# Attention head outputs transposed by VectorE 32x32 blocks and a DRAM round trip instead of TensorE, with rescheduled waits

A Trainium2 kernel in raw Bass, reviewed for correctness before it was run.

## The reference

~~~python
import math
import jax, jax.numpy as jnp
from jax import lax
import numpy as np
D_MODEL = 2048
BATCH = 1
SEQ = 256
DEPTH = 1
MLA_HEADS = 8
MLA_NOPE = 128
MLA_ROPE = 64
MLA_V = 128
KV_RANK = 512
ROPE_THETA = 10000.0
MLA_WIDTH = MLA_HEADS * MLA_V
DIFF_HEADS = 8
DIFF_QK = 64
DIFF_V = 2 * DIFF_QK
DIFF_WIDTH = DIFF_HEADS * DIFF_V
Q_BLOCK = 128
EPS = 1e-6
NEG_INF = -1e30
SPLITS = (
    MLA_HEADS * (MLA_NOPE + MLA_ROPE),
    KV_RANK,
    MLA_ROPE,
    DIFF_HEADS * 2 * DIFF_QK,
    DIFF_HEADS * 2 * DIFF_QK,
    DIFF_WIDTH,
    MLA_WIDTH,
    DIFF_WIDTH,
    D_MODEL,
    D_MODEL,
)
IN_WIDTH = sum(SPLITS)
kernel_name = "hybrid_mla_diffattn_gated_block"
def rms_norm(x, g):
    xf = x.astype(jnp.float32)
    y = xf * lax.rsqrt(jnp.mean(xf * xf, axis=-1, keepdims=True) + EPS)
    return (y * g.astype(jnp.float32)).astype(x.dtype)
def rope(x, pos):
    half = x.shape[-1] // 2
    inv = ROPE_THETA ** (-jnp.arange(half, dtype=jnp.float32) / half)
    ang = pos.astype(jnp.float32)[..., None] * inv
    cos = jnp.cos(ang)[:, :, None, :]
    sin = jnp.sin(ang)[:, :, None, :]
    x1 = x[..., :half].astype(jnp.float32)
    x2 = x[..., half:].astype(jnp.float32)
    out = jnp.concatenate([x1 * cos - x2 * sin, x2 * cos + x1 * sin], axis=-1)
    return out.astype(x.dtype)
def mla_attention(q_nope, q_rope, k_nope, k_rope, v):
    B, S, H, dv = v.shape
    scale = (MLA_NOPE + MLA_ROPE) ** -0.5
    k_idx = jnp.arange(S)
    def block(i):
        start = i * Q_BLOCK
        qn = lax.dynamic_slice_in_dim(q_nope, start, Q_BLOCK, axis=1)
        qr = lax.dynamic_slice_in_dim(q_rope, start, Q_BLOCK, axis=1)
        s = (jnp.einsum('bqhd,bkhd->bhqk', qn, k_nope).astype(jnp.float32)
             + jnp.einsum('bqhd,bkd->bhqk', qr, k_rope).astype(jnp.float32)) * scale
        q_idx = start + jnp.arange(Q_BLOCK)
        causal = k_idx[None, :] <= q_idx[:, None]
        s = jnp.where(causal[None, None], s, NEG_INF)
        p = jax.nn.softmax(s, axis=-1)
        return jnp.einsum('bhqk,bkhd->bqhd', p.astype(v.dtype), v)
    out = lax.map(block, jnp.arange(S // Q_BLOCK))
    return out.transpose(1, 0, 2, 3, 4).reshape(B, S, H, dv)
def diff_attention(q, k, v, pos, lam):
    B, S, H, dv = v.shape
    scale = DIFF_QK ** -0.5
    slopes = 2.0 ** (-8.0 * jnp.arange(1, H + 1, dtype=jnp.float32) / H)
    posf = pos.astype(jnp.float32)
    k_idx = jnp.arange(S)
    def block(i):
        start = i * Q_BLOCK
        qb = lax.dynamic_slice_in_dim(q, start, Q_BLOCK, axis=1)
        pq = lax.dynamic_slice_in_dim(posf, start, Q_BLOCK, axis=1)
        s = jnp.einsum('bqhcd,bkhcd->bchqk', qb, k).astype(jnp.float32) * scale
        dist = jnp.abs(pq[:, :, None] - posf[:, None, :])
        s = s - slopes[None, None, :, None, None] * dist[:, None, None]
        q_idx = start + jnp.arange(Q_BLOCK)
        causal = k_idx[None, :] <= q_idx[:, None]
        s = jnp.where(causal[None, None, None], s, NEG_INF)
        p = jax.nn.softmax(s, axis=-1)
        a = p[:, 0] - lam * p[:, 1]
        return jnp.einsum('bhqk,bkhd->bqhd', a.astype(v.dtype), v)
    out = lax.map(block, jnp.arange(S // Q_BLOCK))
    return out.transpose(1, 0, 2, 3, 4).reshape(B, S, H, dv)
def setup_inputs(seed: int = 0) -> dict:
    key = jax.random.key(seed)
    ks = jax.random.split(key, 20)
    f32 = jnp.float32
    def w(k, shape, fan_in, mult=1.0):
        return jax.random.normal(k, shape, f32) * (mult * fan_in ** -0.5)
    def gain(k, shape):
        return 1.0 + 0.02 * jax.random.normal(k, shape, f32)
    x = jax.random.normal(ks[0], (BATCH, SEQ, D_MODEL), f32)
    c = jax.random.normal(ks[1], (BATCH, D_MODEL), f32)
    positions = jnp.broadcast_to(jnp.arange(SEQ, dtype=jnp.int32)[None, :], (BATCH, SEQ))
    return {
        "x": x,
        "c": c,
        "positions": positions,
        "w_ada": w(ks[2], (DEPTH, D_MODEL, 3 * D_MODEL), D_MODEL, 0.2),
        "b_ada": 0.01 * jax.random.normal(ks[3], (DEPTH, 3 * D_MODEL), f32),
        "g_pre": gain(ks[4], (DEPTH, D_MODEL)),
        "w_in": w(ks[5], (DEPTH, D_MODEL, IN_WIDTH), D_MODEL),
        "g_kv": gain(ks[6], (DEPTH, KV_RANK)),
        "w_ukv": w(ks[7], (DEPTH, KV_RANK, MLA_HEADS * (MLA_NOPE + MLA_V)), KV_RANK),
        "lambda_q1": 0.1 * jax.random.normal(ks[8], (DEPTH, DIFF_QK), f32),
        "lambda_k1": 0.1 * jax.random.normal(ks[9], (DEPTH, DIFF_QK), f32),
        "lambda_q2": 0.1 * jax.random.normal(ks[10], (DEPTH, DIFF_QK), f32),
        "lambda_k2": 0.1 * jax.random.normal(ks[11], (DEPTH, DIFF_QK), f32),
        "g_subln": gain(ks[12], (DEPTH, DIFF_V)),
        "w_o_mla": w(ks[13], (DEPTH, MLA_WIDTH, D_MODEL), MLA_WIDTH),
        "w_o_diff": w(ks[14], (DEPTH, DIFF_WIDTH, D_MODEL), DIFF_WIDTH),
        "w_out": w(ks[15], (DEPTH, D_MODEL, D_MODEL), D_MODEL),
        "g_post": gain(ks[16], (DEPTH, D_MODEL)),
    }
def reference(x, c, positions, w_ada, b_ada, g_pre, w_in, g_kv, w_ukv,
              lambda_q1, lambda_k1, lambda_q2, lambda_k2, g_subln,
              w_o_mla, w_o_diff, w_out, g_post):
    B, S, _ = x.shape
    split_points = []
    acc = 0
    for n in SPLITS[:-1]:
        acc += n
        split_points.append(acc)
    for l in range(DEPTH):
        lambda_init = 0.8 - 0.6 * math.exp(-0.3 * l)
        ada = c @ w_ada[l] + b_ada[l]
        shift, scale, gate = jnp.split(ada, 3, axis=-1)
        h = rms_norm(x, g_pre[l]) * (1.0 + scale[:, None]) + shift[:, None]
        proj = h @ w_in[l]
        (q_mla, c_kv, k_rope, q_diff, k_diff, v_diff,
         gate_mla, gate_diff, mg_mla, mg_diff) = jnp.split(proj, split_points, axis=-1)
        q_mla = q_mla.reshape(B, S, MLA_HEADS, MLA_NOPE + MLA_ROPE)
        q_nope = q_mla[..., :MLA_NOPE]
        q_rope = rope(q_mla[..., MLA_NOPE:], positions)
        kv = rms_norm(c_kv, g_kv[l]) @ w_ukv[l]
        kv = kv.reshape(B, S, MLA_HEADS, MLA_NOPE + MLA_V)
        k_nope = kv[..., :MLA_NOPE]
        v_mla = kv[..., MLA_NOPE:]
        k_rope = rope(k_rope[:, :, None, :], positions)[:, :, 0]
        o_mla = mla_attention(q_nope, q_rope, k_nope, k_rope, v_mla).reshape(B, S, MLA_WIDTH)
        y_mla = (o_mla * jax.nn.silu(gate_mla)) @ w_o_mla[l]
        lam = (jnp.exp(jnp.sum(lambda_q1[l].astype(jnp.float32) * lambda_k1[l].astype(jnp.float32)))
               - jnp.exp(jnp.sum(lambda_q2[l].astype(jnp.float32) * lambda_k2[l].astype(jnp.float32)))
               + lambda_init)
        qd = q_diff.reshape(B, S, DIFF_HEADS, 2, DIFF_QK)
        kd = k_diff.reshape(B, S, DIFF_HEADS, 2, DIFF_QK)
        vd = v_diff.reshape(B, S, DIFF_HEADS, DIFF_V)
        o_diff = diff_attention(qd, kd, vd, positions, lam)
        o_diff = (rms_norm(o_diff, g_subln[l]) * (1.0 - lambda_init)).reshape(B, S, DIFF_WIDTH)
        y_diff = (o_diff * jax.nn.silu(gate_diff)) @ w_o_diff[l]
        merged = jax.nn.sigmoid(mg_mla) * y_mla + jax.nn.sigmoid(mg_diff) * y_diff
        y = merged @ w_out[l]
        x = x + gate[:, None] * rms_norm(y, g_post[l])
    return x
_drawn_inputs = setup_inputs
def setup_inputs(seed=0):
    import zlib
    import numpy as np
    out = dict(_drawn_inputs(seed))
    spreads = {}
    factors = {'b_ada': 4.638,
     'g_pre': 8.0,
     'g_kv': 8.0,
     'lambda_q1': 3.606,
     'lambda_k1': 193.784,
     'lambda_q2': 200.0,
     'g_subln': 143.095,
     'g_post': 80.458,
     'lambda_k2': 3.066}
    for name, (base, spread) in spreads.items():
        noise = np.random.default_rng([zlib.crc32(name.encode()), seed]).standard_normal(out[name].shape)
        drawn = base * np.exp(spread * noise) if base else spread * noise
        out[name] = __import__('jax').numpy.asarray(drawn.astype(out[name].dtype))
    for name, factor in factors.items():
        out[name] = (out[name] * factor).astype(out[name].dtype)
    return out
~~~

## The kernel before

This version passed the check below.

Parts that the change does not touch are left out, as marked.

~~~python
from contextlib import ExitStack
import math
import concourse.bass as bass
from concourse import mybir
F32 = mybir.dt.float32
F32R = mybir.dt.float32r
BF16 = mybir.dt.bfloat16
I32 = mybir.dt.int32
ALU = mybir.AluOpType
ACT = mybir.ActivationFunctionType
AX_X = mybir.AxisListType.X
P = 128
D = 2048
SEQ = 256
TOK = SEQ // P
KT = D // P
CH = 512
HEADS = 8
NOPE = 128
ROPE = 64
HALF = ROPE // 2
QH = NOPE + ROPE
RANK = 512
DQK = 64
EPS = 1e-6
NEG_INF = -1e30
MLA_SCALE = (NOPE + ROPE) ** -0.5
DIFF_SCALE = DQK ** -0.5
LAMBDA_INIT = 0.8 - 0.6 * math.exp(-0.3 * 0)
SLOPES = [2.0 ** (-8.0 * (h + 1) / HEADS) for h in range(HEADS)]
ROPE_FREQ = [10000.0 ** (-i / HALF) for i in range(HALF)]
RING = 4
ADA_RING = 8
PIECE = 1024
KEYS = P + SEQ
C_Q, C_CKV, C_KR = 0, 1536, 2048
C_QD, C_KD, C_VD, C_GM, C_GD, C_MM, C_MD = 2112, 3136, 4160, 5184, 6208, 7232, 9280
V_SHIFT, V_SCALE, V_GPRE, V_C, V_GKV, V_GSUB = 0, 16, 32, 48, 64, 68
NVEC = 69
SQ_SCALE, SQ_CLAMP, SQ_LIMIT = 2.0 ** -40, 2.0 ** 25, 2.0 ** (128 - 80)
MIX_LIMIT = 2.0 ** 118
BIG_TURN = 2.0 * math.pi * 512
BIG_PARTS = (3216.0, 0.99072265625, 0.00015461970178876072)
TURN_PARTS = (6.283203125, -1.7814338207244873e-05, -3.4822063010864213e-09)
ROUND_MAGIC = 12582912.0
# ... lines 46 to 56 left out
TURN = "turn"
PERIODS = [
# ... lines 59 to 69 left out
VISITS = [(j, *step) for j, period in enumerate(PERIODS) for step in period if isinstance(step, tuple)]
OPENING = [v for v, visit in enumerate(VISITS) if visit[1] not in [w[1] for w in VISITS[:v]]]
SEEDED = [v for v in range(8, 27) if v != 12]
ADDING = [6] + [v for v in range(len(VISITS)) if v not in OPENING and v not in SEEDED]
COPIED = [v for v in range(len(VISITS)) if v not in ADDING]
LAST_VISIT = {visit[1]: v for v, visit in enumerate(VISITS)}
EARLY_PAIRS = {}
for _, job, pairs in VISITS:
    EARLY_PAIRS[job] = EARLY_PAIRS.get(job, 0) + len(pairs)
FIRST_ON_PE = {(7, 1)}
POOL_PART = [()] * 8
OUT_PARTS = [(t, slice(c, c + CH)) for t in range(TOK) for c in range(0, D, CH)]
OUT_PARTS[-1:] = [(TOK - 1, slice(c, c + CH // 2)) for c in (D - CH, D - CH // 2)]
OUT_PARTS.remove((TOK - 1, slice(0, CH)))
LAST_GROUP = 3
PIECES_OF = {"kr": 1, "uk": 2, "uv": 2, "qd": 4, "kd": 4, "wom": 4, "wod": 4}
def hybrid_block(nc, x, c, positions, w_ada, b_ada, g_pre, w_in, g_kv, w_ukv,
# ... lines 87 to 119 left out
    NP = len(pieces)
# ... lines 121 to 123 left out
    POOL_LO = [first_part[j][i] for j in range(KT // 2) for i in POOL_PART[j]]
# ... lines 125 to 149 left out
    with ExitStack() as ctx:
        KB = 1024
# ... lines 152 to 172 left out
        kr_raw_piece = lambda p: w_raw[:, p % RING, :].rearrange("p (t n) -> p t n", n=ROPE)
        r_h_hi, r_h_lo, r_o_hi, r_o_lo = room(16 * KB), room(16 * KB), room(16 * KB), room(16 * KB)
        r_a, r_b, r_c = room(32 * KB), room(24 * KB), room(16 * KB)
        h_both = sb("h_both", [P, 2, KT, SEQ], F32R, r_h_hi)
        h_hi, h_lo = h_both[:, 0, :, :], h_both[:, 1, :, :]
        yg = sb("yg", [P, TOK, D], F32, r_h_hi)
        x_again = sb("x_again", [P, TOK, D], F32, r_h_lo)
        o_hi = sb("o_hi", [P, KT, SEQ], F32R, r_o_hi)
        o_lo = sb("o_lo", [P, KT, SEQ], F32R, r_o_lo)
        xnT = sb("xnT", [P, KT, SEQ], F32, r_o_hi)
        x_tok = sb("x_tok", [P, TOK, D], F32, r_o_lo)
        kr_tok = sb("kr_tok", [P, TOK, ROPE], F32, r_o_hi + 4 * KB)
        kr_dup = sb("kr_dup", [P, TOK, 2 * ROPE], F32, r_o_hi + 5 * KB)
        rot_a = sb("rot_a", [P, HEADS, HALF], F32, r_o_hi + 6 * KB)
        rot_b = sb("rot_b", [P, HEADS, HALF], F32, r_o_hi + 7 * KB)
        ckvT_hi = sb("ckvT_hi", [P, RANK // P, SEQ], F32R, r_o_hi + 8 * KB)
        ckvT_lo = sb("ckvT_lo", [P, RANK // P, SEQ], F32R, r_o_hi + 12 * KB)
        gate_part_sum = sb("gate_part_sum", [P, 4, TOK, CH], F32, r_o_lo)
        qnT = sb("qnT", [P, HEADS, SEQ], F32, r_a)
# ... lines 192 to 231 left out
        m_dram = nc.dram_tensor("m_dram", (3, TOK, P, CH), F32)
# ... lines 233 to 260 left out
        NR = 3 + HEADS
        R_X, R_CKV, R_HEAD, R_Y = 0, 1, 2, 2 + HEADS
# ... lines 263 to 279 left out
        ps = ctx.enter_context(nc.psum_tensor("ps", [P, 8, CH], F32))
        def sem(name):
            return ctx.enter_context(nc.semaphore(name))
# ... lines 283 to 301 left out
        angles_ready, cossin_ready = sem("angles_ready"), sem("cossin_ready")
        lam_dots, lam_exps = sem("lam_dots"), sem("lam_exps")
        ckv_sq, ckv_scaled, ckv_hi, ckv_lo = sem("ckv_sq"), sem("ckv_scaled"), sem("ckv_hi"), sem("ckv_lo")
        scores_ready, scores_read, max_ready, exps_done = (
            sem("scores_ready"), sem("scores_read"), sem("max_ready"), sem("exps_done"))
        weights_ready = sem("weights_ready")
        pT_made, pT_copied = sem("pT_made"), sem("pT_copied")
        out_made, head_sq, o_gated_ready = sem("out_made"), sem("head_sq"), sem("o_gated_ready")
        o_hi_ready, o_lo_ready = sem("o_hi_ready"), sem("o_lo_ready")
        sig_ready, merged_ready = sem("sig_ready"), sem("merged_ready")
        m_blocks, m_written, m_turned = sem("m_blocks"), sem("m_written"), sem("m_turned")
        mT_made, m_hi_ready, m_lo_ready = sem("mT_made"), sem("m_hi_ready"), sem("m_lo_ready")
        gate_hi, gate_lo = sem("gate_hi"), sem("gate_lo")
        gate_used, gate_summed, gate_copied, gg_ready, bias_in, post_in = (
            sem("gate_used"), sem("gate_summed"), sem("gate_copied"), sem("gg_ready"), sem("bias_in"), sem("post_in"))
        x_again_in, out_ready, out_done = (
            sem("x_again_in"), sem("out_ready"), sem("out_done"))
        y_made = sem("y_made")
        y_squared = [sem(f"y_squared{t}") for t in range(TOK)]
# ... lines 321 to 336 left out
        QK_JOBS = [("qd", n) for n in range(4)] + [("kd", n) for n in range(4)]
        def dve_reads(kind, n):
            return by_dve.index(acc_of[kind, n]) + 1
        def wait_lo(eng, p):
            if p in POOL_LO:
                eng.wait_ge(lo_pool, POOL_LO.index(p) + 1)
            else:
                eng.wait_ge(lo_done, p + 1 - sum(b < p for b in POOL_LO))
        def wait_visit(eng, v):
            if v in COPIED:
                eng.wait_ge(early_copied, COPIED.index(v) + 1)
            else:
                eng.wait_ge(early_added, ADDING.index(v) + 1)
        def wait_all_visits(eng):
            eng.wait_ge(early_copied, len(COPIED))
            eng.wait_ge(early_added, len(ADDING))
        def wait_acc_read(eng, a):
            if a in by_dve:
                eng.wait_ge(acc_read_dve, by_dve.index(a) + 1)
            elif pieces[start[a]][1] == "wout":
                eng.wait_ge(yg_ready, TOK * (pieces[start[a]][2] + 1))
            else:
                eng.wait_ge(acc_read_act, by_act.index(a) + 1)
        MLA0 = first_piece("uk", 0) + 7
        DIFF0 = first_piece("mm", 0) + 5
        mla_at = [(MLA0 + h // 2 * 8, MLA0 + 4 * h + 4, MLA0 + 4 * h + 8, MLA0 + 4 * h + (12 if h < HEADS - 1 else 10))
                  for h in range(HEADS)]
        diff_at = []
        for place in (DIFF0 + 10 * u for u in range(HEADS // 2)):
            diff_at += [(place, place + 6, place + 10, place + 16),
                        (place, place + 6, place + 16, place + (20 if len(diff_at) < HEADS - 2 else 19))]
        heads_at = mla_at + diff_at
        out_at = sorted({at[2] for at in heads_at} | {at[3] for at in heads_at})
        def values_made(m):
            return out_at.index(heads_at[m][2]) + 1
        def values_in(m):
            return ps[:, 7, 0:SEQ] if m < HEADS else ps[:, 7, SEQ:2 * SEQ]
        def output_in(m):
            return ps[:, 7 if m < HEADS else 6, SEQ:2 * SEQ]
        def turned_probs(m):
            return probsT if m < HEADS or m % 2 == 0 else probsT_odd
        def turned_out(m):
            return out_at.index(heads_at[m][3]) + 1
        G_QN, G_CKV, G_QR, G_KR = 0, 4, 6, 8
        N_GROUPS = G_KR + 1
# ... lines 382 to 417 left out
        M_WRITE = 8
        POST0 = first_piece("mm", 0) + 14
        @block.sync
        def _(sp):
            for t in range(TOK):
                sp.dma_start(x_tok[:, t, :], x[0, t * P:(t + 1) * P, :]).then_inc(x_in[t], 16)
            def load_ada(j, q):
                n = j * (KT // 2) + q
                if n >= ADA_RING:
                    sp.wait_ge(ada_used, n - ADA_RING + 1)
                if j == 1 and (q, 1) in FIRST_ON_PE:
                    sp.wait_ge(ada_direct, 1)
                for s in range(2):
                    col = s * D + j * 2 * P
# ... lines 432 to 434 left out
            def load_gate(k):
                n, i = k // (KT // 2), k % (KT // 2)
                if k >= 4:
                    sp.wait_ge(gate_used, 2 * (k - 3))
                elif k >= 2:
                    sp.wait_ge(piece_used, last_piece("uv", 1) + 1)
                else:
                    sp.wait_ge(silu_ready, 4)
                col = 2 * D + n * CH
                sp.dma_start(gate_slot(k).rearrange("p (t n) -> p t n", t=2),
                             w_ada[0, 2 * i * P:2 * (i + 1) * P, col:col + CH]
                             .rearrange("(t p) n -> p t n", p=P)).then_inc(gate_in[k % 4], 16)
            def load_bias_gain():
                sp.wait_ge(out_made, values_made(HEADS - 1))
                for n in range(4):
                    rows = slice(n * P // 4, (n + 1) * P // 4)
# ... lines 451 to 454 left out
            def spread_gate(n):
                sp.wait_ge(gg_ready, 1)
                rows = slice(n * P // 4, (n + 1) * P // 4)
                for q in range(4):
                    sp.dma_start(post_gain[q * P // 4:(q + 1) * P // 4, n * CH:(n + 1) * CH],
                                 gate_rows[rows, :]).then_inc(post_in, 16)
            def load_piece(p, kind, n, i):
                if p >= RING:
                    wait_lo(sp, p - RING)
                dst = w_raw[:, p % RING, :]
                if kind in ("uk", "uv"):
                    dst = dst.rearrange("p (t h d) -> p t h d", h=4, d=P)
                    for t in range(2):
                        sp.dma_start(dst[:, t, :, :], piece_source(kind, n, i)[:, t, :, :]).then_inc(raw_in[p % RING], 16)
                    return
                dst = dst.rearrange("p (t n) -> p t n", n={"kr": ROPE, "qd": 2 * P, "kd": 2 * P}.get(kind, CH))
                sp.dma_start(dst, piece_source(kind, n, i)).then_inc(raw_in[p % RING], 16)
            for q in range(KT // 2):
                load_ada(0, q)
            load_piece(0, *pieces[0][1:4])
            for p, (a, kind, n, i, first, last) in enumerate(pieces):
# ... lines 476 to 479 left out
                if p == 40:
                    with nc.allow_non_contiguous_dma(reason="256 positions, once"):
                        sp.dma_start(pos_q[:, :], positions[0, :].rearrange("(t p) -> p t", p=P)).then_inc(pos_in, 16)
                if p == 41:
                    sp.dma_start(pos_row[:, :], positions[0, :].partition_broadcast(P)).then_inc(pos_row_in, 16)
                if 42 <= p < 46:
                    v = (lambda_q1, lambda_k1, lambda_q2, lambda_k2)[p - 42]
                    sp.dma_start(lam_in[:, p - 42, :], v[0, :].partition_broadcast(P)).then_inc(lam_ld, 16)
                if p in gate_load_at:
                    load_gate(gate_load_at[p])
                if p == POST0:
                    load_bias_gain()
                for n_out in range(3):
                    if p == last_piece("wod", n_out) + M_WRITE:
                        sp.wait_ge(m_blocks, n_out + 1)
                        sp.dma_start(m_dram[n_out, :, :, :].rearrange("t p c -> p t c"), m_block[n_out][:, :, :]).then_inc(m_written, 16)
                    if p == last_piece("wod", n_out) + M_WRITE + 2:
                        sp.wait_ge(m_written, 16 * (n_out + 1))
                        for j in range(4):
                            src = m_dram[n_out, :, :, :].rearrange("t (i a) (k j b) -> a k (t i) j b", a=32, j=4, b=32)[:, :, :, j, :]
                            dst = m_turn[n_out][32 * j:32 * (j + 1), :, :].rearrange("a k (i b) -> a k i b", b=32)
                            with nc.allow_non_contiguous_dma(reason="blocks of 32 tokens"):
                                sp.dma_start(dst, src).then_inc(m_turned, 16)
                if POST0 + 10 <= p < POST0 + 14:
                    spread_gate(p - POST0 - 10)
                if kind == "wout" and n >= 1 and i % 2 == 0 and n < 3:
                    part = (n - 1) * 4 + i // 2
                    t, half = part // 4, slice(part % 4 * CH, (part % 4 + 1) * CH)
                    sp.wait_ge(piece_used, last_piece("md", 3) + 1)
                    sp.dma_start(x_again[:, t, half], x[0, t * P:(t + 1) * P, half]).then_inc(x_again_in, 16)
            for k, (t, part) in enumerate(OUT_PARTS):
                sp.wait_ge(out_ready, k + 1)
                sp.dma_start(out[0, t * P:(t + 1) * P, part], yg[:, t, part]).then_inc(out_done, 16)
            sp.wait_ge(out_done, 16 * (len(OUT_PARTS) + 1))
        @block.gpsimd
        def _(pool):
# ... lines 516 to 657 left out
        def act_seed(v):
            def run(eng):
                wait_visit(eng, v - 2)
                if turned_before(v):
                    eng.wait_ge(ada_read, turned_before(v))
                wait_visit(eng, max(w for w in range(v) if VISITS[w][1] == VISITS[v][1]))
                act.copy(ps[:, early_bank(v):early_bank(v) + TOK, :], part_sum(VISITS[v][1])).then_inc(early_seeded, 1)
            return run
# ... lines 666 to 725 left out
        def act_copy_probs(m):
            def run(eng):
                eng.wait_ge(pT_made, m + 1)
                used = m - 1 if m <= HEADS else m - 2
                if m >= 1 and m != HEADS + 1:
                    eng.wait_ge(out_made, values_made(used))
                bank = 6 if m < HEADS else 4 + m % 2
                act.copy(turned_probs(m)[:, :], ps[:, bank, 0:KEYS]).then_inc(pT_copied, 1)
            return run
        def act_o_hi(m):
            def run(eng):
                eng.wait_ge(out_made, turned_out(m))
                if m < HEADS // 2:
                    eng.wait_ge(scores_ready, 2 * (m + 1))
                scale = 1.0 if m < HEADS else cols[:, NVEC:NVEC + 1]
                act.activation(o_hi[:, m, :], output_in(m), ACT.Copy, scale=scale).then_inc(o_hi_ready, 1)
            return run
        def act_gate_hi(n):
            def run(eng):
                eng.wait_ge(gate_used, KT * (n + 1))
                if n == 0:
                    act.copy(ones_r[:, :], ones[:, :])
                if n >= 1:
                    eng.wait_ge(gate_summed, n)
                act.copy(gate_high[:, :], ada_acc[:, n % 2, :]).then_inc(gate_hi, 1)
# ... lines 751 to 805 left out
            act_after[last_piece("uk", n) + 3].append(act_read(acc_of["uk", n], read_uk(n)))
            act_after[last_piece("uk", n) + 5].append(act_kn_hi(n))
            act_after[last_piece("uv", n) + 3].append(act_read(acc_of["uv", n], read_uv(n)))
        for m, (kind, n) in enumerate(QK_JOBS):
            act_after[last_piece(kind, n) + 3].append(act_qk_low(m))
        for h in range(HEADS):
            s, t, v, g = mla_at[h]
            act_after[s + 5 + h % 2 * 2].append(act_exps(h))
            act_after[t + 4].append(act_copy_probs(h))
            act_after[g + 4].append(act_o_hi(h))
            s, t, v, g = diff_at[h]
            act_after[s + 5 + h % 2].append(act_exps(HEADS + h))
            act_after[t + 4].append(act_copy_probs(HEADS + h))
            act_after[g + 4].append(act_o_hi(HEADS + h))
        for n in range(4):
            act_after[last_piece("mm", n) + 5].append(act_read(acc_of["mm", n], read_sigmoid(n)))
            act_after[last_piece("md", n) + 3].append(act_read(acc_of["md", n], read_sigmoid(4 + n)))
            act_after[min(last_piece("wout", n) + 3, NP - 1)].append(read_y(n))
        q_end = PH1
        group_at = {}
        for g in range(4):
            group_at[G_QN + g] = (q_end + 4 + g // 2 * 2, q_end + 8 + g // 2)
        for g in range(2):
# ... lines 829 to 854 left out
        def _(eng):
# ... lines 856 to 870 left out
            def make_first_h():
# ... lines 872 to 876 left out
                for k in range(2):
                    act.activation(stage[:, 0, k * SEQ:(k + 1) * SEQ], xnT[:, k, :], ACT.Identity,
                                   scale=mod_gain[:, k:k + 1], bias=mod_shift[:, k:k + 1]).then_inc(h_first_full, 1)
            def sum_mod(j):
                eng.wait_ge(ada_turned, j + 1)
# ... lines 882 to 1019 left out
        def mla_max(h):
            def run(eng):
                eng.wait_ge(scores_ready, 2 * (h // 2 + 1))
                diagonal = ps[:, 4 + h % 2, 0:2 * SEQ].rearrange("p (b n) -> p b n", b=2)[:, :, 0:P]
                link(eng, dve.tensor_tensor(diagonal, diagonal, causal[:, :].unsqueeze(1).to_broadcast([P, 2, P]), ALU.add))
# ... lines 1025 to 1031 left out
        def add_early(v):
            def run(eng):
                job = VISITS[v][1]
                if v in OPENING:
                    eng.wait_ge(piece_used, visit_end[v] + 1)
                    dve.tensor_copy(part_sum(job), ps[:, early_bank(v):early_bank(v) + TOK, :]).then_inc(early_added, 1)
                    return
                wait_visit(eng, max(w for w in range(v) if VISITS[w][1] == job))
                eng.wait_ge(piece_used, visit_end[v] + 1)
                dve.tensor_tensor(early_dst(eng, v), part_sum(job), ps[:, early_bank(v):early_bank(v) + TOK, :], ALU.add).then_inc(early_added, 1)
            return run
        def add_late(job):
            def run(eng):
# ... lines 1045 to 1048 left out
                dst = part if job[0] == "gate" else v_diff[:, :, job[1] * CH:(job[1] + 1) * CH]
                dve.tensor_tensor(dst, part, ps[:, banks(a):banks(a) + TOK, :], ALU.add).then_inc(acc_read_dve, 1)
            return run
        def join_qk(m):
            def run(eng):
                kind, n = QK_JOBS[m]
                eng.wait_ge(qk_low, m + 1)
                eng.wait_ge(scores_ready, 2 * (min(n, 1) if kind == "qd" else n) + 2)
                b = banks(acc_of[kind, n])
                dst = (qdT if kind == "qd" else kdT)[:, 2 * n:2 * n + 2, :]
                dve.tensor_tensor(dst, stage[:, m % 2, :].rearrange("p (c s) -> p c s", c=2), ps[:, b:b + 2, 0:SEQ],
                                  ALU.add).then_inc(acc_read_dve, 1)
            return run
        def mla_recip(h):
            def run(eng):
                eng.wait_ge(exps_done, h + 1)
                link(eng, dve.reciprocal(recip[:, h % 2, 0:2], sums[:, h % 2, 0:2]))
            return run
        def mla_out(h):
            def run(eng):
                eng.wait_ge(out_made, values_made(h))
                if h == 0:
                    eng.wait_ge(silu_ready, 4)
                if h >= 1:
                    eng.wait_ge(out_made, turned_out(h - 1))
                for t in range(TOK):
                    ins = dve.scalar_tensor_tensor(
                        out=o_gated[:, t, :], in0=ps[:, 7, t * P:(t + 1) * P], scalar=recip[:, h % 2, t:t + 1],
                        in1=silu_gate[:, 0, t, h * P:(h + 1) * P], op0=ALU.mult, op1=ALU.mult)
                ins.then_inc(o_gated_ready, 1)
            return run
        def dve_o_lo(m):
            def run(eng):
                src = output_in(m)
                eng.wait_ge(o_hi_ready, m + 1)
                if m < HEADS:
                    ins = dve.tensor_tensor(o_lo[:, m, :], src, o_hi[:, m, :].bitcast(F32), ALU.subtract)
                else:
                    ins = dve.scalar_tensor_tensor(out=o_lo[:, m, :], in0=src, scalar=cols[:, NVEC:NVEC + 1],
                                                   in1=o_hi[:, m, :].bitcast(F32), op0=ALU.mult, op1=ALU.subtract)
                ins.then_inc(o_lo_ready, 1)
            return run
        def diff_scores(h):
            m = HEADS + h
            def run(eng):
                if m % 2 == h % 2 and m >= 2:
                    eng.wait_ge(pT_made, m - 1)
                eng.wait_ge(scores_ready, HEADS + 2 * (h // 2 + 1))
                if diff_at[h][0] in out_at:
                    eng.wait_ge(out_made, out_at.index(diff_at[h][0]) + 1)
                dst = probs[:, m % 2, :, :]
                for bank, lo, keys in ((4, P, SEQ), (6, 0, P)):
                    if bank == 6:
                        eng.wait_ge(o_hi_ready, sum(at[3] <= diff_at[h][0] for at in heads_at))
                    ins = dve.scalar_tensor_tensor(
                        out=dst[:, :, lo:lo + keys], in0=dist[:, lo:lo + keys].unsqueeze(1).to_broadcast([P, 2, keys]),
                        scalar=-SLOPES[h] / DIFF_SCALE, in1=ps[:, bank:bank + 2, h % 2 * keys:(h % 2 + 1) * keys],
                        op0=ALU.mult, op1=ALU.add)
                link(eng, ins)
                dve.tensor_reduce(maxes[:, m % 2, 0:2], dst[:, :, 0:P], AX_X, ALU.max).then_inc(scores_read, 1)
                link(eng, dve.tensor_reduce(maxes[:, m % 2, 2:4], dst[:, :, P:KEYS], AX_X, ALU.max))
                by_map = lambda x: x[:, m % 2, :].rearrange("p (b w) -> p b w", w=2)
                dve.scalar_tensor_tensor(out=by_map(neg_max), in0=by_map(maxes), scalar=-DIFF_SCALE,
# ... lines 1112 to 1130 left out
        def head_squares(h):
            def run(eng):
                eng.wait_ge(out_made, values_made(HEADS + h))
                if h == 0:
                    eng.wait_ge(gate_summed, 4)
# ... lines 1136 to 1141 left out
                    part = tmp[:, t * P:(t + 1) * P]
                    ins = dve.scalar_tensor_tensor(out=tmp[:, SEQ + t * P:SEQ + (t + 1) * P], in0=part, scalar=-SQ_CLAMP,
                                                   in1=part, op0=ALU.max, op1=ALU.mult,
                                                   accum_out=sumsq[:, R_HEAD + h, t:t + 1])
                ins.then_inc(head_sq, 1)
            return run
        def diff_out(h):
            def run(eng):
                eng.wait_ge(rstd_ready, R_HEAD + h)
                eng.wait_ge(out_made, turned_out(HEADS + h - 1))
                for t in range(TOK):
                    ins = dve.scalar_tensor_tensor(
                        out=o_gated[:, t, :], in0=values_in(HEADS + h)[:, t * P:(t + 1) * P],
                        scalar=rstd[:, R_HEAD + h, t:t + 1],
                        in1=silu_gate[:, 1, t, h * P:(h + 1) * P], op0=ALU.mult, op1=ALU.mult)
                ins.then_inc(o_gated_ready, 1)
            return run
        def merge_mla(n):
            def run(eng):
                a = acc_of["wom", n]
                eng.wait_ge(piece_used, end[a] + 1)
                eng.wait_ge(acc_read_act, by_act.index(acc_of["mm", n]) + 1)
                for t in range(TOK):
                    ins = dve.tensor_tensor(merged[:, t, n * CH:(n + 1) * CH], ps[:, banks(a) + t, :],
                                            stage[:, t, :], ALU.mult)
                ins.then_inc(acc_read_dve, 1)
            return run
        def merge_diff(n):
            def run(eng):
                a = acc_of["wod", n]
                eng.wait_ge(piece_used, end[a] + 1)
                eng.wait_ge(acc_read_act, by_act.index(acc_of["md", n]) + 1)
                for t in range(TOK):
                    link(eng, dve.tensor_tensor(stage[:, t, :], ps[:, banks(a) + t, :], stage[:, t, :], ALU.mult))
# ... lines 1176 to 1183 left out
        def dve_m_lo(n):
# ... lines 1185 to 1190 left out
            return run
        def add_rows(eng, acc, src, cc, fresh, last, signal):
            if fresh:
                ins = dve.tensor_scalar(acc, src, cc, None, ALU.mult)
# ... lines 1195 to 1250 left out
        for n in range(2):
            dve_after[last_piece("uk", n) + 6 + 3 * n].append(kn_low(n))
        for h in range(HEADS):
            dve_after[diff_at[h][0] + 4].append(diff_scores(h))
        for h in range(HEADS):
            s, t, v, g = mla_at[h]
            dve_after[s + 4 + h % 2 * 2].append(mla_max(h))
            dve_after[t + 4].append(mla_recip(h))
            dve_after[v + 4].append(mla_out(h))
            dve_after[g + 4].append(dve_o_lo(h))
            s, t, v, g = diff_at[h]
            dve_after[g + 4].append(dve_o_lo(HEADS + h))
            dve_after[v + 4].append(head_squares(h))
        for h in range(HEADS):
            s, t, v, g = diff_at[h]
            dve_after[s + 6 + h % 2].append(diff_weights(h))
        for h in range(HEADS):
            dve_after[diff_at[h][2] + 5].append(diff_out(h))
        for n in range(4):
            dve_after[last_piece("wom", n) + 3].append(merge_mla(n))
            dve_after[last_piece("wod", n) + 3].append(merge_diff(n))
# ... lines 1272 to 1279 left out
        def _(eng):
# ... lines 1281 to 1337 left out
            def angles(part):
                ang, k_, r_, s_, c_ = (angle[:, i, :] for i in range(5))
                def turns(dst, src, turn):
                    link(eng, dve.tensor_scalar(dst, src, 1.0 / turn, ROUND_MAGIC, ALU.mult, ALU.add))
                    link(eng, dve.tensor_scalar(dst, dst, ROUND_MAGIC, None, ALU.subtract))
                def less(dst, k, part, src):
                    link(eng, dve.scalar_tensor_tensor(out=dst, in0=k, scalar=-part, in1=src, op0=ALU.mult, op1=ALU.add))
                if part == 0:
# ... lines 1346 to 1464 left out
        def _(pe):
# ... lines 1466 to 1491 left out
            def first_direct(q):
# ... lines 1493 to 1497 left out
                ins.then_inc(ada_direct, 1)
            def first_acc(t, done, first=False, last=False):
                pe.wait_ge(done, KT // 2)
                return first_sum(lambda b: ada_acc[:, t, b * P:(b + 1) * P], ones[:, :], first, last)
# ... lines 1502 to 1534 left out
            def mla_scores(u):
                pe.wait_ge(tr_copied, copied(N_GROUPS))
                pe.wait_ge(rope_low, N_GROUPS - G_QR)
                pe.wait_ge(acc_read_act, by_act.index(acc_of["uk", u // 2]) + 1)
                if u >= 1:
                    pe.wait_ge(exps_done, 2 * u)
# ... lines 1541 to 1550 left out
                for w, t, lo, keys in parts:
                    for k_part in (kr_hi, kr_lo):
                        ins = mm(ps[:, 4 + w, lo:lo + keys], lhsT=qr_both[u // 2][:, w, u % 2, t * P:(t + 1) * P],
                                 rhs=k_part[:, 0:keys], start=False, stop=t == TOK - 1 and k_part is kr_lo,
                                 skip_group_check=True)
                ins.then_inc(scores_ready, 2)
            def diff_scores_pe(u):
                place = diff_at[2 * u][0]
                if u == 0:
                    pe.wait_ge(acc_read_dve, dve_reads("kd", 3))
                else:
                    pe.wait_ge(scores_read, 2 * u)
                pe.wait_ge(pT_copied, sum(at[1] < place for at in heads_at))
                pe.wait_ge(o_gated_ready, sum(at[2] < place for at in heads_at))
                pe.wait_ge(o_lo_ready, sum(at[3] < place for at in heads_at))
                pe.wait_ge(gate_copied, sum(at < place for at in gate_sum_at))
                for h in (2 * u, 2 * u + 1):
                    for t, bank, keys in ((0, 6, P), (1, 4, SEQ)):
                        for w in range(2):
                            half = slice(w * DQK, (w + 1) * DQK)
                            ins = mm(ps[:, bank + w, h % 2 * keys:(h % 2 + 1) * keys], lhsT=qdT[half, h, t * P:(t + 1) * P],
                                     rhs=kdT[half, h, 0:keys], start=True, stop=True)
                ins.then_inc(scores_ready, 2)
            def transpose_probs(m):
                if m < HEADS:
# ... lines 1576 to 1584 left out
                    pe.wait_ge(weights_ready, m - HEADS + 1)
                    pe.wait_ge(scores_read, (m - HEADS) // 2 * 2 + 2)
                for k in range(3):
                    ins = tr(ps[:, bank, k * P:(k + 1) * P], probs[:, m % 2, 0, k * P:(k + 1) * P], ident[:, :])
                ins.then_inc(pT_made, 1)
            def values(m):
                pe.wait_ge(pT_copied, m + 1)
                if m >= 1:
                    pe.wait_ge(o_gated_ready, m)
                    if turned_out(m - 1) < values_made(m):
                        pe.wait_ge(o_lo_ready, m)
                if m < HEADS:
                    pe.wait_ge(acc_read_act, by_act.index(acc_of["uv", m // 4]) + 1)
                if m == HEADS:
                    pe.wait_ge(acc_read_dve, dve_reads("vd", 1))
                h = m % HEADS
                v = ((lambda t: v_mla[:, t, h, :]) if m < HEADS else (lambda t: v_diff[:, t, h * P:(h + 1) * P]))
                o, pT = values_in(m), turned_probs(m)
                mm(o[:, 0:P], lhsT=pT[:, 0:P], rhs=v(0), start=True, stop=True)
                mm(o[:, P:2 * P], lhsT=pT[:, P:2 * P], rhs=v(0), start=True, stop=False)
                mm(o[:, P:2 * P], lhsT=pT[:, 2 * P:3 * P], rhs=v(1), start=False, stop=True).then_inc(out_made, 1)
            def transpose_out(m):
                pe.wait_ge(o_gated_ready, m + 1)
                if m >= 1:
                    pe.wait_ge(o_lo_ready, m)
                for t in range(TOK):
                    ins = tr(output_in(m)[:, t * P:(t + 1) * P], o_gated[:, t, :], ident[:, :])
                if heads_at[m][3] not in [at[2] for at in heads_at]:
                    ins.then_inc(out_made, 1)
            def transpose_merged(n):
                pe.wait_ge(acc_read_dve, dve_reads("wod", n))
                for b in range(4):
                    for t in range(TOK):
                        ins = tr(ps[:, 4 + b // 2, b % 2 * SEQ + t * P:b % 2 * SEQ + (t + 1) * P],
                                 merged[:, t, n * CH + b * P:n * CH + (b + 1) * P], ident[:, :])
                ins.then_inc(mT_made, 1)
            def gate_sum(n):
# ... lines 1622 to 1633 left out
                mm(ps[:, 6, :], lhsT=ones_r[:, :], rhs=ada_low[:, n % 2, :], start=False,
                   stop=True).then_inc(gate_summed, 1)
            def turn_kr():
                pe.wait_ge(acc_read_dve, dve_reads("kr", 0))
                wait_all_visits(pe)
                for t in range(TOK):
                    ins = tr(ps[:, 7, t * P:(t + 1) * P], kr_raw[:, t * P:(t + 1) * P], ident[:, :])
                ins.then_inc(kr_turned, 1)
            pe_after[PH1 + 3].append(turn_kr)
            for g in range(N_GROUPS):
                pe_after[group_at[g][0]].append(lambda g=g: group(g))
            for u in range(HEADS // 2):
                pe_after[diff_at[2 * u][0]].append(lambda u=u: diff_scores_pe(u))
            for m, place in enumerate(heads_at):
                pe_after[place[3]].append(lambda m=m: transpose_out(m))
            for m, place in enumerate(heads_at):
                pe_after[place[2]].append(lambda m=m: values(m))
            for m, place in enumerate(heads_at):
                pe_after[place[1]].append(lambda m=m: transpose_probs(m))
            for h in range(HEADS):
                if h % 2 == 0:
                    pe_after[mla_at[h][0]].append(lambda h=h: mla_scores(h // 2))
            for n in range(4):
                if n == 3:
# ... lines 1658 to 1678 left out
            first_direct(7)
            first_acc(0, ada_used, last=True).then_inc(ada_turned, 1)
            for p, (a, kind, n, i, first, last) in enumerate(pieces[:NP - LAST_GROUP]):
                if p in sum_before:
# ... lines 1683 to 1685 left out
                if kind == "early" and first:
                    if turned_before(n):
                        pe.wait_ge(ada_read, turned_before(n))
                    if n in SEEDED:
                        pe.wait_ge(early_seeded, SEEDED.index(n) + 1)
                    elif n >= 2:
                        wait_visit(pe, n - 2)
                if kind == "uk" and n == 0 and first:
                    pe.wait_ge(ckv_lo, 2)
                if kind == "wom" and n == 0 and first:
                    pe.wait_ge(o_lo_ready, HEADS)
                if kind == "wod" and n == 0 and first:
                    pe.wait_ge(o_lo_ready, 2 * HEADS)
                if kind == "wout" and n == 0:
                    pe.wait_ge(m_lo_ready, i // 2 + 1)
# ... lines 1701 to 1798 left out
_INS = ["x", "c", "positions", "w_ada", "b_ada", "g_pre", "w_in", "g_kv", "w_ukv",
        "lambda_q1", "lambda_k1", "lambda_q2", "lambda_k2", "g_subln",
        "w_o_mla", "w_o_diff", "w_out", "g_post"]
def kernel(**inputs):
# ... lines 1803 to 1808 left out
    for name in _INS:
        a = _np.ascontiguousarray(inputs[name])
        arrays[f"in_{name}"] = a
        args.append(nc.dram_tensor(f"in_{name}", a.shape, _mybir.dt.from_np(a.dtype), kind="ExternalInput").ap())
    shape = (1, 256, 2048)
    args.append(nc.dram_tensor("out", shape, _mybir.dt.float32, kind="ExternalOutput").ap())
# ... lines 1815 to 1818 left out
~~~

## The change

Fourteen of the sixteen head outputs leave the TensorE transpose path. VectorE transposes `o_gated` in 32x32 blocks into `o_block(m)`. The sync queue writes that to `o_dram` and reads it back with the blocks rearranged into `o_turn`, and the hi/lo split then works from SBUF. Heads 7 and 15 stay on TensorE, where latency matters most. The waits that guarded the old PSUM outputs are narrowed to those two heads, which frees TensorE time and PSUM bank traffic.

~~~diff
--- before.py
+++ after.py
@@ -178,8 +178,12 @@
         yg = sb("yg", [P, TOK, D], F32, r_h_hi)
         x_again = sb("x_again", [P, TOK, D], F32, r_h_lo)
         o_hi = sb("o_hi", [P, KT, SEQ], F32R, r_o_hi)
         o_lo = sb("o_lo", [P, KT, SEQ], F32R, r_o_lo)
+        o_block_mla = sb("o_block_mla", [P, 2, SEQ], F32, r_a)
+        o_block_diff = sb("o_block_diff", [P, KT, SEQ], F32, r_o_hi)
+        o_turn = sb("o_turn", [P, KT, SEQ], F32, r_o_lo)
+        o_dram = nc.dram_tensor("o_dram", (2 * HEADS, TOK, P, P), F32)
         xnT = sb("xnT", [P, KT, SEQ], F32, r_o_hi)
         x_tok = sb("x_tok", [P, TOK, D], F32, r_o_lo)
         kr_tok = sb("kr_tok", [P, TOK, ROPE], F32, r_o_hi + 4 * KB)
         kr_dup = sb("kr_dup", [P, TOK, 2 * ROPE], F32, r_o_hi + 5 * KB)
@@ -307,8 +311,9 @@
         weights_ready = sem("weights_ready")
         pT_made, pT_copied = sem("pT_made"), sem("pT_copied")
         out_made, head_sq, o_gated_ready = sem("out_made"), sem("head_sq"), sem("o_gated_ready")
         o_hi_ready, o_lo_ready = sem("o_hi_ready"), sem("o_lo_ready")
+        o_blocks, o_written, o_turned = sem("o_blocks"), sem("o_written"), sem("o_turned")
         sig_ready, merged_ready = sem("sig_ready"), sem("merged_ready")
         m_blocks, m_written, m_turned = sem("m_blocks"), sem("m_written"), sem("m_turned")
         mT_made, m_hi_ready, m_lo_ready = sem("mT_made"), sem("m_hi_ready"), sem("m_lo_ready")
         gate_hi, gate_lo = sem("gate_hi"), sem("gate_lo")
@@ -365,9 +370,19 @@
         for place in (DIFF0 + 10 * u for u in range(HEADS // 2)):
             diff_at += [(place, place + 6, place + 10, place + 16),
                         (place, place + 6, place + 16, place + (20 if len(diff_at) < HEADS - 2 else 19))]
         heads_at = mla_at + diff_at
-        out_at = sorted({at[2] for at in heads_at} | {at[3] for at in heads_at})
+        ON_PE = (HEADS - 1, 2 * HEADS - 1)
+        BY_DMA = [m for m in range(2 * HEADS) if m not in ON_PE]
+        out_at = sorted({at[2] for at in heads_at} | {heads_at[m][3] for m in ON_PE})
+        o_write_at = {heads_at[m][2] + (8 if m < HEADS else 10): m for m in BY_DMA}
+        o_read_at = {heads_at[m][2] + (12 if m >= HEADS or m == 3 else 10): m for m in BY_DMA}
+        o_ready_at = [heads_at[m][3] + 4 if m in ON_PE else heads_at[m][2] + (11 if m >= HEADS else 12 if m == 3 else 10)
+                      for m in range(2 * HEADS)]
+        def pe_outputs_read(place, at_place=False):
+            return max([m + 1 for m in ON_PE if heads_at[m][3] < place + at_place], default=0)
+        def o_block(m):
+            return o_block_mla[:, m % 2, :] if m < HEADS else o_block_diff[:, m, :]
         def values_made(m):
             return out_at.index(heads_at[m][2]) + 1
         def values_in(m):
             return ps[:, 7, 0:SEQ] if m < HEADS else ps[:, 7, SEQ:2 * SEQ]
@@ -486,8 +501,23 @@
                     v = (lambda_q1, lambda_k1, lambda_q2, lambda_k2)[p - 42]
                     sp.dma_start(lam_in[:, p - 42, :], v[0, :].partition_broadcast(P)).then_inc(lam_ld, 16)
                 if p in gate_load_at:
                     load_gate(gate_load_at[p])
+                if p in o_write_at:
+                    m = o_write_at[p]
+                    sp.wait_ge(o_blocks, BY_DMA.index(m) + 1)
+                    sp.dma_start(o_dram[m, :, :, :].rearrange("t p d -> p t d"),
+                                 o_block(m).rearrange("p (t d) -> p t d", t=TOK)).then_inc(o_written, 16)
+                if p in o_read_at:
+                    m = o_read_at[p]
+                    sp.wait_ge(o_written, 16 * (BY_DMA.index(m) + 1))
+                    if m < HEADS // 2:
+                        sp.wait_ge(scores_ready, 2 * (m + 1))
+                    for j in range(4):
+                        src = o_dram[m, :, :, :].rearrange("t (i a) (j b) -> a (t i) j b", a=32, j=4)[:, :, j, :]
+                        dst = o_turn[32 * j:32 * (j + 1), m, :].rearrange("a (i b) -> a i b", b=32)
+                        with nc.allow_non_contiguous_dma(reason="blocks of 32 tokens"):
+                            sp.dma_start(dst, src).then_inc(o_turned, 16)
                 if p == POST0:
                     load_bias_gain()
                 for n_out in range(3):
                     if p == last_piece("wod", n_out) + M_WRITE:
@@ -733,13 +763,16 @@
                 act.copy(turned_probs(m)[:, :], ps[:, bank, 0:KEYS]).then_inc(pT_copied, 1)
             return run
         def act_o_hi(m):
             def run(eng):
-                eng.wait_ge(out_made, turned_out(m))
+                if m in ON_PE:
+                    eng.wait_ge(out_made, turned_out(m))
+                else:
+                    eng.wait_ge(o_turned, 4 * 16 * (BY_DMA.index(m) + 1))
                 if m < HEADS // 2:
                     eng.wait_ge(scores_ready, 2 * (m + 1))
                 scale = 1.0 if m < HEADS else cols[:, NVEC:NVEC + 1]
-                act.activation(o_hi[:, m, :], output_in(m), ACT.Copy, scale=scale).then_inc(o_hi_ready, 1)
+                act.activation(o_hi[:, m, :], output_in(m) if m in ON_PE else o_turn[:, m, :], ACT.Copy, scale=scale).then_inc(o_hi_ready, 1)
             return run
         def act_gate_hi(n):
             def run(eng):
                 eng.wait_ge(gate_used, KT * (n + 1))
@@ -811,13 +844,13 @@
         for h in range(HEADS):
             s, t, v, g = mla_at[h]
             act_after[s + 5 + h % 2 * 2].append(act_exps(h))
             act_after[t + 4].append(act_copy_probs(h))
-            act_after[g + 4].append(act_o_hi(h))
+            act_after[o_ready_at[h]].append(act_o_hi(h))
             s, t, v, g = diff_at[h]
             act_after[s + 5 + h % 2].append(act_exps(HEADS + h))
             act_after[t + 4].append(act_copy_probs(HEADS + h))
-            act_after[g + 4].append(act_o_hi(HEADS + h))
+            act_after[o_ready_at[HEADS + h]].append(act_o_hi(HEADS + h))
         for n in range(4):
             act_after[last_piece("mm", n) + 5].append(act_read(acc_of["mm", n], read_sigmoid(n)))
             act_after[last_piece("md", n) + 3].append(act_read(acc_of["md", n], read_sigmoid(4 + n)))
             act_after[min(last_piece("wout", n) + 3, NP - 1)].append(read_y(n))
@@ -1063,24 +1096,31 @@
             def run(eng):
                 eng.wait_ge(exps_done, h + 1)
                 link(eng, dve.reciprocal(recip[:, h % 2, 0:2], sums[:, h % 2, 0:2]))
             return run
+        def block_squares(eng, m):
+            eng.wait_ge(o_gated_ready, m + 1)
+            if m < HEADS:
+                eng.wait_ge(scores_ready, 2)
+            if 2 <= m < HEADS:
+                eng.wait_ge(o_written, 16 * (BY_DMA.index(m) - 1))
+            dve.transpose(o_block(m), o_gated[:, :, :].rearrange("p t d -> p (t d)")).then_inc(o_blocks, 1)
         def mla_out(h):
             def run(eng):
                 eng.wait_ge(out_made, values_made(h))
                 if h == 0:
                     eng.wait_ge(silu_ready, 4)
-                if h >= 1:
-                    eng.wait_ge(out_made, turned_out(h - 1))
                 for t in range(TOK):
                     ins = dve.scalar_tensor_tensor(
                         out=o_gated[:, t, :], in0=ps[:, 7, t * P:(t + 1) * P], scalar=recip[:, h % 2, t:t + 1],
                         in1=silu_gate[:, 0, t, h * P:(h + 1) * P], op0=ALU.mult, op1=ALU.mult)
                 ins.then_inc(o_gated_ready, 1)
+                if h in BY_DMA:
+                    block_squares(eng, h)
             return run
         def dve_o_lo(m):
             def run(eng):
-                src = output_in(m)
+                src = output_in(m) if m in ON_PE else o_turn[:, m, :]
                 eng.wait_ge(o_hi_ready, m + 1)
                 if m < HEADS:
                     ins = dve.tensor_tensor(o_lo[:, m, :], src, o_hi[:, m, :].bitcast(F32), ALU.subtract)
                 else:
@@ -1098,9 +1138,9 @@
                     eng.wait_ge(out_made, out_at.index(diff_at[h][0]) + 1)
                 dst = probs[:, m % 2, :, :]
                 for bank, lo, keys in ((4, P, SEQ), (6, 0, P)):
                     if bank == 6:
-                        eng.wait_ge(o_hi_ready, sum(at[3] <= diff_at[h][0] for at in heads_at))
+                        eng.wait_ge(o_hi_ready, pe_outputs_read(diff_at[h][0], True))
                     ins = dve.scalar_tensor_tensor(
                         out=dst[:, :, lo:lo + keys], in0=dist[:, lo:lo + keys].unsqueeze(1).to_broadcast([P, 2, keys]),
                         scalar=-SLOPES[h] / DIFF_SCALE, in1=ps[:, bank:bank + 2, h % 2 * keys:(h % 2 + 1) * keys],
                         op0=ALU.mult, op1=ALU.add)
@@ -1147,21 +1187,26 @@
             return run
         def diff_out(h):
             def run(eng):
                 eng.wait_ge(rstd_ready, R_HEAD + h)
-                eng.wait_ge(out_made, turned_out(HEADS + h - 1))
+                if HEADS + h - 1 in ON_PE:
+                    eng.wait_ge(out_made, turned_out(HEADS + h - 1))
                 for t in range(TOK):
                     ins = dve.scalar_tensor_tensor(
                         out=o_gated[:, t, :], in0=values_in(HEADS + h)[:, t * P:(t + 1) * P],
                         scalar=rstd[:, R_HEAD + h, t:t + 1],
                         in1=silu_gate[:, 1, t, h * P:(h + 1) * P], op0=ALU.mult, op1=ALU.mult)
                 ins.then_inc(o_gated_ready, 1)
+                if HEADS + h in BY_DMA:
+                    block_squares(eng, HEADS + h)
             return run
         def merge_mla(n):
             def run(eng):
                 a = acc_of["wom", n]
                 eng.wait_ge(piece_used, end[a] + 1)
                 eng.wait_ge(acc_read_act, by_act.index(acc_of["mm", n]) + 1)
+                if n == 0:
+                    eng.wait_ge(o_written, 16 * (HEADS - 1))
                 for t in range(TOK):
                     ins = dve.tensor_tensor(merged[:, t, n * CH:(n + 1) * CH], ps[:, banks(a) + t, :],
                                             stage[:, t, :], ALU.mult)
                 ins.then_inc(acc_read_dve, 1)
@@ -1256,11 +1301,11 @@
             s, t, v, g = mla_at[h]
             dve_after[s + 4 + h % 2 * 2].append(mla_max(h))
             dve_after[t + 4].append(mla_recip(h))
             dve_after[v + 4].append(mla_out(h))
-            dve_after[g + 4].append(dve_o_lo(h))
+            dve_after[o_ready_at[h]].append(dve_o_lo(h))
             s, t, v, g = diff_at[h]
-            dve_after[g + 4].append(dve_o_lo(HEADS + h))
+            dve_after[o_ready_at[HEADS + h]].append(dve_o_lo(HEADS + h))
             dve_after[v + 4].append(head_squares(h))
         for h in range(HEADS):
             s, t, v, g = diff_at[h]
             dve_after[s + 6 + h % 2].append(diff_weights(h))
@@ -1561,9 +1606,10 @@
                 else:
                     pe.wait_ge(scores_read, 2 * u)
                 pe.wait_ge(pT_copied, sum(at[1] < place for at in heads_at))
                 pe.wait_ge(o_gated_ready, sum(at[2] < place for at in heads_at))
-                pe.wait_ge(o_lo_ready, sum(at[3] < place for at in heads_at))
+                if pe_outputs_read(place):
+                    pe.wait_ge(o_lo_ready, pe_outputs_read(place))
                 pe.wait_ge(gate_copied, sum(at < place for at in gate_sum_at))
                 for h in (2 * u, 2 * u + 1):
                     for t, bank, keys in ((0, 6, P), (1, 4, SEQ)):
                         for w in range(2):
@@ -1590,9 +1636,9 @@
             def values(m):
                 pe.wait_ge(pT_copied, m + 1)
                 if m >= 1:
                     pe.wait_ge(o_gated_ready, m)
-                    if turned_out(m - 1) < values_made(m):
+                    if m - 1 in ON_PE and turned_out(m - 1) < values_made(m):
                         pe.wait_ge(o_lo_ready, m)
                 if m < HEADS:
                     pe.wait_ge(acc_read_act, by_act.index(acc_of["uv", m // 4]) + 1)
                 if m == HEADS:
@@ -1604,10 +1650,10 @@
                 mm(o[:, P:2 * P], lhsT=pT[:, P:2 * P], rhs=v(0), start=True, stop=False)
                 mm(o[:, P:2 * P], lhsT=pT[:, 2 * P:3 * P], rhs=v(1), start=False, stop=True).then_inc(out_made, 1)
             def transpose_out(m):
                 pe.wait_ge(o_gated_ready, m + 1)
-                if m >= 1:
-                    pe.wait_ge(o_lo_ready, m)
+                if pe_outputs_read(heads_at[m][3]):
+                    pe.wait_ge(o_lo_ready, pe_outputs_read(heads_at[m][3]))
                 for t in range(TOK):
                     ins = tr(output_in(m)[:, t * P:(t + 1) * P], o_gated[:, t, :], ident[:, :])
                 if heads_at[m][3] not in [at[2] for at in heads_at]:
                     ins.then_inc(out_made, 1)
@@ -1643,10 +1689,10 @@
             for g in range(N_GROUPS):
                 pe_after[group_at[g][0]].append(lambda g=g: group(g))
             for u in range(HEADS // 2):
                 pe_after[diff_at[2 * u][0]].append(lambda u=u: diff_scores_pe(u))
-            for m, place in enumerate(heads_at):
-                pe_after[place[3]].append(lambda m=m: transpose_out(m))
+            for m in ON_PE:
+                pe_after[heads_at[m][3]].append(lambda m=m: transpose_out(m))
             for m, place in enumerate(heads_at):
                 pe_after[place[2]].append(lambda m=m: values(m))
             for m, place in enumerate(heads_at):
                 pe_after[place[1]].append(lambda m=m: transpose_probs(m))
~~~

## The check

The check is the build for the chip, then a run in the instruction-level simulator with its race detector on. The run must end, and the outputs must be finite and agree with the reference within bounds. The ways it can end:

A. it passes
B. a data race: two accesses to the same memory (SBUF, PSUM or DRAM) that nothing orders, a PSUM bank conflict among them
C. a semaphore race: a wait that different increments can meet, or an increment or clear that is not ordered with a wait and can change what the wait sees
D. deadlock or hang: instructions wait on each other for ever, whether the build finds the cycle, the simulator stops, or the run times out
E. NaN or inf turns up in an output or on the way
F. wrong values: finite, but they differ from the reference by more than the check allows
G. a read of memory that was never written or still holds another tile's data, or an access out of bounds
H. the build refuses the kernel: no space, an operand or instruction that the hardware rules do not allow, or a check of the builder such as low-precision accumulation
I. the chip stops the program with an error

## The review, before the run

**`o_written` (least trust).** One semaphore counts the writes of all fourteen heads. The DMA page of the Trainium skill says completions are not FIFO and that two DMAs in flight must not share a semaphore in this way.

Places below are offsets from MLA0.
- Writes sit at `heads_at[m][2] + 8`, so heads 0 to 6 write at 16, 20, 24, 28, 32, 36 and 40.
- Reads sit at `+ 10`, but at `+ 12` for m == 3, so they fall at 18, 22, 26, 32, 34, 38 and 42.
- Normally the wait of read(m) runs on SP before write(m+1) is issued, which makes the count unambiguous.
- At 32, write(4) and read(3) meet, and `if p in o_write_at:` stands first in the code. SP issues write(4) and only then waits for 64. Five writes (80 counts) have been issued, so 48 plus the 16 of write(4) meets the wait as well as write(3) does.

Nothing else orders write(3) before write(4). Block 4 waits only for `16 * (4 - 1)` = 48, which covers writes 0 to 2. Block 5 on VectorE waits for 64 to reuse slot 1, which write(3) reads.

The diff heads write at DIFF0+20, 26, 30, 36, 40, 46, 50 and read at 22, 28, 32, 38, 42, 48, 52. Each read precedes the next write, so these are safe.

**`o_turned`.** Each head adds 4 x 16, and ScalarE waits for `4 * 16 * (index + 1)`. Read(4) is issued at SP place 34, whose load appears to be gated only by the low part of piece 30. `act_o_hi(3)` and `dve_o_lo(3)` run at place 32. The four DMAs of read(4) can therefore be in flight while ScalarE waits for 256. This is a second wait of the same kind around head 3. For the diff heads, ready is at v+11 and the next read at v+16 or later, behind the low part of v+12, so they are ordered.

**`o_gated`.** The transpose waits for `o_gated_ready, m + 1`. The next head's overwrite on VectorE comes behind the `link` wait of `mla_recip` or `head_squares`, which is issued after the transpose. Head 8 still waits for the TensorE transpose of head 7. Safe.

**`o_block_mla`.** It covers the first two heads of `qnT`, and `scores_ready, 2` frees those. The added wait for 112 in `merge_mla(0)` covers the later tenant. The hidden lines keep this from being fully closed.

**`o_block_diff`, `o_turn`.** The block slot m is overwritten by `o_hi[:, m]` only after `o_turned`, hence after the write. `o_lo` is computed in place over `o_turn` after `o_hi_ready`. Older tenants are covered by `silu_ready, 4`, by `scores_ready, 2 * (m + 1)`, and by `gate_summed, 4` before the diff blocks.

**Layout.** `o_dram[t, 32i+a, 32j+b]` holds token 32i+b, feature 32j+a. The read puts it at partition 32j+a, column 128t+32i+b. The merge `(t i)` is uniform, since 128*128 = 4*32*128. This matches the existing `m_dram` scheme.

**PSUM.** Only heads 7 (bank 7) and 15 (bank 6) still land there. `values(8)` and, from u = 1 on, `diff_scores_pe` wait for `o_lo_ready` 8. `diff_scores` still waits for the `out_made` of its place. No bank conflict found.

**Counts and order.** `out_made` gets 16 + 2 increments, matching `out_at`. `turned_out` stays valid for every head. Heads 6 and 7 share ready place 42 and are appended in order on both engines.

**Deadlock.** Write(m) needs the block from v+4 or v+5, four or more places earlier. Read at v+12 with ready at v+11 is safe through the four-piece ring.

**Numerics.** The block transpose and the copies do not change values.

Chances: A 0.19, B 0.11, C 0.62, D 0.03, E 0.01, F 0.01, G 0.01, H 0.02, I 0.00.
Forecast: C

## The result

The version failed with a semaphore race.

~~~text
SemaphoreRace: Activation (I-2004) waits for semaphore $177 o_turned >= 256, which can be met by SP (I-676) (incremented it to 208), SP (I-677) (incremented it to 224), SP (I-678) (incremented it to 240), SP (I-679) (incremented it to 256) and also by SP (I-679) (incremented it to 256), SP (I-687) (incremented it to 272), SP (I-688) (incremented it to 288), SP (I-689) (incremented it to 304): on hardware the wait may pass after either.
~~~

## The repair

A later version passed the same check. Against the failing version:

~~~diff
--- before.py
+++ after.py
@@ -506,18 +506,20 @@
                     m = o_write_at[p]
                     sp.wait_ge(o_blocks, BY_DMA.index(m) + 1)
                     sp.dma_start(o_dram[m, :, :, :].rearrange("t p d -> p t d"),
                                  o_block(m).rearrange("p (t d) -> p t d", t=TOK)).then_inc(o_written, 16)
                 if p in o_read_at:
                     m = o_read_at[p]
                     sp.wait_ge(o_written, 16 * (BY_DMA.index(m) + 1))
                     if m < HEADS // 2:
                         sp.wait_ge(scores_ready, 2 * (m + 1))
+                    if m:
+                        sp.wait_ge(o_turned, 4 * 16 * BY_DMA.index(m))
                     for j in range(4):
                         src = o_dram[m, :, :, :].rearrange("t (i a) (j b) -> a (t i) j b", a=32, j=4)[:, :, j, :]
                         dst = o_turn[32 * j:32 * (j + 1), m, :].rearrange("a (i b) -> a i b", b=32)
                         with nc.allow_non_contiguous_dma(reason="blocks of 32 tokens"):
                             sp.dma_start(dst, src).then_inc(o_turned, 16)
                 if p == POST0:
                     load_bias_gain()
                 for n_out in range(3):
                     if p == last_piece("wod", n_out) + M_WRITE:
~~~

## Why

**The fault.** All fourteen DMA-turned heads raise one semaphore, `o_turned`. Each head issues four DMAs with `sp.dma_start(dst, src).then_inc(o_turned, 16)`. ScalarE waits for a running total: `eng.wait_ge(o_turned, 4 * 16 * (BY_DMA.index(m) + 1))`. That total proves head m's data only if no later head's DMAs can be in flight before head m's have landed. In the failing version SP never waits on `o_turned`, so nothing on SP directly enforces this.

**The arithmetic.** Heads 0, 1 and 2 account for 3 x 64 = 192. The four increments 208, 224, 240 and 256 (I-676 to I-679) are therefore the DMAs of head 3. The increments 272, 288 and 304 (I-687 to I-689) are the first three of head 4. The wait for 256 is 4 x 16 x (3 + 1), which is `act_o_hi(3)`. If three of head 4's DMAs finish before three of head 3's, the count also reaches 192 + 64 = 256.

**Why head 3.** With places counted from MLA0, the `m == 3` exception in `o_read_at` delays head 3's read to 20 + 12 = 32. Head 4 keeps 24 + 10 = 34. Head 3's consumers run at place 32 as well.

The other MLA reads are four or more places apart: 18, 22, 26, then 34, 38, 42. That distance appears to order them indirectly. A load on SP waits through `wait_lo(sp, p - RING)` for the low part of the piece four back, which appears to be VectorE work; whether VectorE has by then passed the earlier head's `dve_o_lo` depends on lines that are left out.

A gap of two places is shorter than the ring of four, so that chain does not close between heads 3 and 4. The one wait in the read block that applies to head 4 is on `o_written`, because `if m < HEADS // 2:` is false for it.

**The repair.** The single added pair, `if m:` with `sp.wait_ge(o_turned, 4 * 16 * BY_DMA.index(m))`, makes SP wait for every earlier head's full count before it issues head m's four DMAs. When SP waits for 256, only four heads' DMAs exist, so 256 has one meaning. Head 4's increments can no longer help to satisfy ScalarE's wait.

By induction this holds for every DMA-turned head, whatever the place spacing, as long as SP issues the reads in head order. It is a cure, not a silencing, and its price is that SP may block briefly. It cannot add a cycle, since the awaited DMAs are already issued. The diff contains nothing else.

**Not settled.** The review's first suspect, the overlap of write(4) with read(3)'s wait on `o_written`, is left unchanged by the repair, and the repaired version passed. Either lines left out order those two writes, or the checker does not count that case. The evidence does not say which, nor whether it is safe on hardware. The exact load order on SP around places 28 to 34 also lies in left-out lines.

## On a chip

Yes, it could do silent harm: ScalarE could read partitions of `o_turn[:, 3, :]` that have not landed, and a late DMA could overwrite `o_lo[:, 3, :]`, which occupies the same bytes. This rests on the code and on the Trainium skill's DMA page, which says that DMAs in flight sharing one semaphore can meet a wait early and reports stale partitions seen on trn2. No chip run of this kernel is shown.

## The review in hindsight

The forecast was right, and the review contains the reported race. It placed read(4) at place 34, apparently gated only by the low part of piece 30, against `act_o_hi(3)` at place 32, and said that read(4)'s DMAs "can therefore be in flight while ScalarE waits for 256". That comparison of place spacing with ring depth shows that the ring does not order heads 3 and 4.

The ranking did not match the report, though the run does not show the `o_written` concern to be wrong on a chip, and one sentence claims too much. The review gave the least trust to `o_written` and wrote "Nothing else orders write(3) before write(4)". The tool named `o_turned` instead, and the version that kept the `o_written` code as it was passed the check. The statement is true of the printed waits, but parts of the SP loop and of the VectorE schedule were left out, so it should have been marked as open. The `o_turned` wait was described as "a second wait of the same kind" when it was the one the checker reported.

## What to carry to other kernels

When several DMA batches raise one counting semaphore, check for each wait whether the next batch can be issued before the previous one has landed. Look for what keeps a later batch from being issued before the earlier one is known to have landed, such as a wait by the issuer for that total or a chain back from the consumer, or for a separate semaphore for each slot in flight. Where order comes only indirectly from a prefetch ring, compare the distance between consecutive batches with the ring depth, and look hardest at any item given a special-case place, such as `m == 3` here.
